# A change to a kernel

A Trainium2 kernel in Tile for eight cores. Each change is traced through the code before it is run; then its result is given, and at the end why.

## The inputs

From the reference program:

~~~python
D_MODEL = 1024
BATCH = 1
SEQ = 1024
DEPTH = 1
CHUNK = 64
N_Q_HEADS = 8
N_KV_HEADS = 2
GQA_GROUP = N_Q_HEADS // N_KV_HEADS
HEAD_DIM = 64
ATT_WIDTH = N_Q_HEADS * HEAD_DIM
ATT_KV_WIDTH = N_KV_HEADS * HEAD_DIM
WINDOW = 128
BAND_CHUNKS = WINDOW // CHUNK
ROPE_THETA = 10000.0
DN_HEADS = 4
DN_HEAD_DIM = 128
DN_WIDTH = DN_HEADS * DN_HEAD_DIM
DN_QKV = 3 * DN_WIDTH
CONV_K = 4
D_FF = 4 * D_MODEL
N_BRANCHES = 2
IN_SPLITS = (ATT_WIDTH, ATT_KV_WIDTH, ATT_KV_WIDTH, DN_QKV, DN_HEADS, DN_HEADS, DN_WIDTH, N_BRANCHES * D_MODEL)
IN_COLS = int(sum(IN_SPLITS))
SPLIT_POINTS = tuple(int(v) for v in np.cumsum(IN_SPLITS)[:-1])
DEEPNORM_ALPHA = (2 * DEPTH) ** 0.25
DEEPNORM_BETA = (8 * DEPTH) ** -0.25
LN_EPS = 1e-5
RMS_EPS = 1e-6
kernel_name = "hybrid_swa_sink_gated_deltanet_deepnorm"
_drawn_inputs = setup_float32
def setup_float32(seed: int = 0) -> dict:
    key = jax.random.key(0)
    ks = jax.random.split(key, 16)
    L = DEPTH
    nrm = jax.random.normal
    x = nrm(ks[0], (BATCH, SEQ, D_MODEL), jnp.float32)
    w_in = nrm(ks[1], (L, D_MODEL, IN_COLS), jnp.float32) * D_MODEL ** -0.5
    attn_sink = nrm(ks[2], (L, N_Q_HEADS), jnp.float32) * 0.5
    conv_w = nrm(ks[3], (L, CONV_K, DN_QKV), jnp.float32) * CONV_K ** -0.5
    a_log = jnp.log(jax.random.uniform(ks[4], (L, DN_HEADS), jnp.float32, minval=1.0, maxval=16.0))
    dt = jnp.exp(jax.random.uniform(ks[5], (L, DN_HEADS), jnp.float32, minval=math.log(1e-3), maxval=math.log(1e-1)))
    dt_bias = dt + jnp.log(-jnp.expm1(-dt))
    dn_norm_w = 1.0 + 0.1 * nrm(ks[6], (L, DN_HEAD_DIM), jnp.float32)
    w_branch_attn = nrm(ks[7], (L, ATT_WIDTH, D_MODEL), jnp.float32) * ATT_WIDTH ** -0.5
    w_branch_dn = nrm(ks[8], (L, DN_WIDTH, D_MODEL), jnp.float32) * DN_WIDTH ** -0.5
    w_out = nrm(ks[9], (L, D_MODEL, D_MODEL), jnp.float32) * (D_MODEL ** -0.5) * DEEPNORM_BETA
    ln1_g = 1.0 + 0.1 * nrm(ks[10], (L, D_MODEL), jnp.float32)
    ln1_b = 0.02 * nrm(ks[11], (L, D_MODEL), jnp.float32)
    w_up = nrm(ks[12], (L, D_MODEL, D_FF), jnp.float32) * D_MODEL ** -0.5
    w_down = nrm(ks[13], (L, D_FF, D_MODEL), jnp.float32) * (D_FF ** -0.5) * DEEPNORM_BETA
    ln2_g = 1.0 + 0.1 * nrm(ks[14], (L, D_MODEL), jnp.float32)
    ln2_b = 0.02 * nrm(ks[15], (L, D_MODEL), jnp.float32)
    return {'x': x, 'w_in': w_in, 'attn_sink': attn_sink, 'conv_w': conv_w, 'a_log': a_log, 'dt_bias': dt_bias, 'dn_norm_w': dn_norm_w, 'w_branch_attn': w_branch_attn, 'w_branch_dn': w_branch_dn, 'w_out': w_out, 'ln1_g': ln1_g, 'ln1_b': ln1_b, 'w_up': w_up, 'w_down': w_down, 'ln2_g': ln2_g, 'ln2_b': ln2_b}
def setup_float32(seed=0):
    import zlib
    import numpy as np
    out = dict(_drawn_inputs(seed))
    spreads = {}
    factors = {'attn_sink': 8.0, 'a_log': 3.564, 'dn_norm_w': 3.307, 'ln1_b': 2.714, 'ln2_b': 2.878}
    for name, (base, spread) in spreads.items():
        noise = np.random.default_rng([zlib.crc32(name.encode()), seed]).standard_normal(out[name].shape)
        drawn = base * np.exp(spread * noise) if base else spread * noise
        out[name] = __import__('jax').numpy.asarray(drawn.astype(out[name].dtype))
    for name, factor in factors.items():
        out[name] = (out[name] * factor).astype(out[name].dtype)
    return out
def setup_inputs():
    return {k: jnp.asarray(v).astype(jnp.bfloat16) for k, v in setup_float32(0).items()}
~~~

## The kernel

This version passes the check below. Parts that the changes do not touch are left out, as marked.

~~~python
import numpy as np
import ml_dtypes
import concourse.bass as bass
from concourse import mybir
from concourse.libnrt import PhysicalAddress, get_dma_mask_from_physical, logical_to_physical_core_id
BF = mybir.dt.bfloat16
F32 = mybir.dt.float32
ACT = mybir.ActivationFunctionType
ALU = mybir.AluOpType
AX = mybir.AxisListType
ALPHA = 2.0 ** 0.25
NEG = -1e30
GROUP = [list(range(8))]
def input_shard_spec():
    return {"w_up": (None, None, ("core_b", "hbm")), "w_down": (None, ("core_b", "hbm"), None)}
def _consts():
    i = np.arange(128)
    e, c = i[:, None], i[None, :]
    blocks = [np.eye(128)]
    rt = np.zeros((128, 128))
    for d in range(128):
        if d % 64 < 32:
# ... lines 23 to 37 left out
    cb = np.concatenate(blocks, axis=1).astype(ml_dtypes.bfloat16)
# ... lines 39 to 42 left out
    for p in range(8):
        tok = np.maximum(np.arange(192) + p * 128 - 64, 0)
        ang = tok[None, :] * inv[:, None]
        core_b[p, :, 0:192] = np.tile(np.cos(ang), (4, 1))
        core_b[p, :, 192:384] = np.tile(np.sin(ang), (4, 1))
# ... lines 48 to 52 left out
class _Arm:
    def __init__(self, arm):
        self.n4 = arm.node_id_4
        self.base = arm.logical - arm.logical % 8
        self.rank = arm.logical % 8
    def send(self, cc, sem, rank, dst, src, engines=0xFFFF):
        ps = logical_to_physical_core_id(self.base + self.rank, self.n4, trn_type="TRN2")
        pd = logical_to_physical_core_id(self.base + rank, self.n4, trn_type="TRN2")
        mask = get_dma_mask_from_physical(ps, pd) & engines
        pa = PhysicalAddress.from_phys(pd, node_id=self.n4)
        cc.remote_dma(dst, src, remote_sem=sem, pid=pa.pnc, routing_id=pa.rid, dma_engine_mask=mask)
        return bin(mask).count("1")
    def fused(self, cc, groups):
        ps = logical_to_physical_core_id(self.base + self.rank, self.n4, trn_type="TRN2")
        xfers = []
        for engines, moves in groups:
            if not moves:
                continue
            pieces = []
            for sem, rank, dst, src in moves:
                pd = logical_to_physical_core_id(self.base + rank, self.n4, trn_type="TRN2")
                assert get_dma_mask_from_physical(ps, pd) & engines == engines
                pa = PhysicalAddress.from_phys(pd, node_id=self.n4)
                pieces.append(([src], [bass.Dst(dst, rid=pa.rid, pnc=pa.pnc, write_sem=sem.sem)]))
            xfers.append(bass.RemoteDMATransfer(dma_engine_mask=engines, pieces=pieces))
        if xfers:
            cc.remote_dma_fused(xfers)
    def mask(self, rank):
        ps = logical_to_physical_core_id(self.base + self.rank, self.n4, trn_type="TRN2")
        return get_dma_mask_from_physical(ps, logical_to_physical_core_id(self.base + rank, self.n4, trn_type="TRN2"))
    def engines(self, src_rank, engines=0xFFFF):
        ps = logical_to_physical_core_id(self.base + src_rank, self.n4, trn_type="TRN2")
        pd = logical_to_physical_core_id(self.base + self.rank, self.n4, trn_type="TRN2")
        return bin(get_dma_mask_from_physical(ps, pd) & engines).count("1")
ARMS = 256
def kernel(tc, ins, outs):
# ... lines 89 to 100 left out
    POOL = [mybir.EngineType.Pool]
    P = lambda **k: tc.tile_pool(**k)
    PS = bass.MemoryType.PSUM
    with P(name="keep", bufs=1) as kp, P(name="wts", bufs=9) as wp, P(name="wk", bufs=2) as sp, \
            P(name="psa", bufs=4, space=PS) as pa, P(name="psc", bufs=2, space=PS) as pc_:
        def ps1(dt=F32, shape=None):
            return pa.tile(shape or [128, 4, 128], dt, tag="a", name="psA")
        def psh():
            return [pc_.tile([128, 2, 128], F32, tag=f"c{b}", name="psC")[:] for b in range(2)]
        def psc(b, shape=None):
            return pc_.tile(shape or [128, 4, 128], F32, tag=f"c{b}", name="psC")
        def TT(o, a, b, op, eng=None):
            (eng or nc.vector).tensor_tensor(out=o, in0=a, in1=b, op=op)
        def STT(o, a, s, b, op0, op1, **k):
            nc.vector.scalar_tensor_tensor(out=o, in0=a, scalar=s, in1=b, op0=op0, op1=op1, **k)
        def TS(o, a, s1, s2, op0, op1=None, eng=None):
            k = {} if op1 is None else {"op1": op1}
            (eng or nc.vector).tensor_scalar(out=o, in0=a, scalar1=s1, scalar2=s2, op0=op0, **k)
        act = nc.scalar.activation
        mm = nc.tensor.matmul
        xt = kp.tile([128, 1024], BF, name="xt")
        xh = kp.tile([64, 1024], BF, tag="t6", name="xh")
        cb = kp.tile([128, cb_np.shape[1] // 128, 128], BF, name="cb")
        uf = kp.tile([128, 128], F32, name="uf")
        cob = kp.tile([128, 512], BF, name="cob")
        cof = kp.tile([128, 16], F32, name="cof")
        wab = kp.tile([128, 8, 8], BF, name="wab")
        small = kp.tile([48, 128], BF, name="small")
        small2 = kp.tile([17, 128], BF, name="small2")
        hv = kp.tile([128, 16], BF, name="hv")
        st_ = kp.tile([128, 8, 4, 128], BF, tag="big", name="every")
        every = st_[:, 0:6].rearrange("p (k a) h c -> p k a h c", a=2)
        s4, so = st_[:, 6], st_[:, 7]
        wview = w_in[0].rearrange("(k p) c -> p k c", p=128)
        def wload(src, k=8, eng=None, after=None):
            t = wp.tile([128, 8, 512], BF, tag="w", name="w")
            v = t[:].rearrange("p k c -> p (k c)").rearrange("p (k c) -> p k c", k=k)
            if after is not None:
                nc.vector.tensor_copy(out=t[0:1, 0, 0:2], in_=after)
            (eng or nc.sync).dma_start(out=v[:, :, : src.shape[2]], in_=src)
            return v
# ... lines 142 to 161 left out
        w_kv = kp.tile([128, 8, 384], BF, tag="t5", name="w_kv")
# ... lines 163 to 166 left out
        w_z = wload(wview[:, :, 2312:2824])
        w_g = [wload(wview[:, :, 2824 + 512 * i: 2824 + 512 * (i + 1)]) for i in range(4)]
        ident, rotm, m_dt, m_dm = cb[:, 0, :], cb[:, 1, :], cb[:, 2, :], cb[:, 3, :]
        lvl = [cb[:, 4 + l, :] for l in range(7)]
        lvl0t, ones, ones128, ones_m, aid_hi, aid_lo = (cb[:, i, :] for i in range(11, 17))
        bcn = lambda ap, n: ap.unsqueeze(1).to_broadcast([128, n, 128])
        bc4 = lambda ap: bcn(ap, 4)
        epst = kp.tile([128, 8], F32, name="epst")
        for i, v in enumerate([1e-6, 128e-6, 1e-6, 1e-5]):
            nc.vector.memset(epst[:, i:i + 1], v)
        xT = kp.tile([128, 8, 192], BF, name="xT")
        smT = kp.tile([128, 65], F32, name="smT")
        pt = ps1(BF, [128, 48])
# ... lines 180 to 190 left out
        pt = ps1(BF, [128, 8, 64])
# ... lines 192 to 194 left out
        own = lambda k: xT[:, k, 64:192]
        hp = kp.tile([128, 7168], BF, tag="d1", name="diag")
# ... lines 197 to 202 left out
        def rsqrt(o, i, eps, n):
            ln = sp.tile([128, n], F32, tag=f"ln{n}", name="ln")
            act(ln[:], i, ACT.Ln, bias=epst[:, eps:eps + 1])
            act(o, ln[:], ACT.Exp, scale=-0.5)
        def sigmoid(o, i):
            e = sp.tile([128, 512], F32, tag="ln512", name="ln")
            act(e[:], i, ACT.Exp, scale=-1.0)
            act(e[:], e[:], ACT.Ln, bias=1.0)
            act(e[:] if o is None else o, e[:], ACT.Exp, scale=-1.0)
            return e
        flat = lambda ap: ap.rearrange("p a b -> p (a b)")
        def proj_conv(w, g):
            u = sp.tile([128, 2, 262], BF, tag="u", name="u")
            pc = ps1()
            for b in range(2):
                pu = ps1(F32, [128, 262])
                for t in range(2):
                    for k in range(8):
                        mm(pu[:, t * 131:t * 131 + 131], lhsT=w[:, k, (b * 2 + t) * 128:(b * 2 + t + 1) * 128], rhs=xT[:, k, 61:192],
                           start=k == 0, stop=k == 7)
                if b:
                    nc.vector.tensor_copy(out=u[:, b], in_=pu[:])
                else:
                    nc.scalar.copy(out=u[:, b], in_=pu[:])
                for t in range(2):
                    for j in range(4):
                        o = t * 131 + j
                        mm(pc[:, b * 2 + t, :], lhsT=diag[:, j * 12 + g * 4 + b * 2 + t, :], rhs=u[:, b, o:o + 128],
                           start=j == 0, stop=j == 3)
            sg = sigmoid(None, flat(pc[:]))
            s = sp.tile([128, 4, 128], BF, tag="s", name="s")
            TT(flat(s[:]), flat(pc[:]), sg[:], ALU.mult)
            return s
        def l2n(s, onesm, eps, name):
            sq = sp.tile([128, 512], BF, tag="sq", name="sq")
            TT(sq[:], flat(s[:]), flat(s[:]), ALU.mult)
            pn = ps1(F32, [128, 512])
            mm(pn[:], lhsT=onesm, rhs=sq[:], start=True, stop=True)
            rn = sp.tile([128, 512], BF, tag="rn", name="rn")
            rsqrt(rn[:], pn[:], eps, 512)
            kn = kp.tile([128, 4, 128], BF, name=name)
            TT(flat(kn[:]), flat(s[:]), rn[:], ALU.mult)
            return kn
# ... lines 246 to 248 left out
        s8 = kp.tile([128, 4, 8], F32, name="s8")
        sc = kp.tile([128, 8, 4], F32, name="sc")
# ... lines 251 to 261 left out
        gb = kp.tile([128, 4, 128], F32, tag="t1", name="gb")
        nc.vector.tensor_copy(out=gb[:], in_=gl.unsqueeze(2).to_broadcast([128, 4, 128]))
        kn = kp.tile([128, 4, 128], BF, name="kn")
        sks = []
        for b in range(2):
# ... lines 267 to 271 left out
            u = sp.tile([128, 262], BF, tag="uk", name="u")
# ... lines 273 to 280 left out
            e = sp.tile([128, 256], F32, tag="ln256", name="ln")
# ... lines 282 to 284 left out
            sk = sp.tile([128, 256], BF, tag="sk", name="sk")
            TT(sk[:], flat(pc[:]), e[:], ALU.mult)
            sqk = sp.tile([128, 256], BF, tag="sqk", name="sqk")
# ... lines 288 to 291 left out
        mm(pgc, lhsT=uf[:], rhs=gl, start=True, stop=True)
# ... lines 293 to 298 left out
        dtm = kp.tile([128, 4, 128], BF, name="dtm")
        dmm = kp.tile([128, 4, 128], BF, name="dmm")
        tmp = kp.tile([128, 2, 4, 128], F32, tag="t3", name="dtmp")
# ... lines 302 to 304 left out
        egr = kp.tile([128, 4, 128], F32, tag="t4", name="egr")
        act(egr[:], pg, ACT.Exp)
        for b in range(2):
# ... lines 308 to 310 left out
            rn = sp.tile([128, 256], BF, tag="rnk", name="rn")
# ... lines 312 to 327 left out
        M = kp.tile([128, 4, 128], BF, name="M")
        kbv = kp.tile([128, 4, 256], BF, name="kbv")
        kpp = kp.tile([128, 4, 128], BF, name="kpp")
        bcs = lambda ap: ap.unsqueeze(2).to_broadcast([128, 4, 128])
        pks = []
        for b in range(2):
# ... lines 334 to 337 left out
            pk = pc_.tile([128, 2, 128], BF, tag=f"c{b}", name="psC")
# ... lines 339 to 341 left out
        kTs = kp.tile([128, 2, 2, 128], BF, tag="yd", name="kT")
# ... lines 343 to 345 left out
        def tri():
            return [sp.tile([128, 2, 128], BF, tag=f"tri{i}", bufs=6, name="tri") for i in range(2)]
        bc2 = lambda ap: bcn(ap, 2)
        X, T, Y = tri(), tri(), tri()
# ... lines 350 to 358 left out
        for l in range(1, 7):
            if l == 5:
                for b in range(2):
                    pv = pc_.tile([128, 2, 128], BF, tag=f"c{b}", name="psC")
# ... lines 363 to 390 left out
            X, T = Xn, Tn
        eid = kp.tile([128, 4, 128], F32, name="eid")
# ... lines 393 to 397 left out
        wu = kp.tile([128, 4, 256], BF, name="wu")
        ab = kp.tile([128, 2, 4, 128], BF, name="ab")
        pwus = [pc_.tile([128, 2, 256], F32, tag=f"c{b}", name="psC") for b in range(2)]
        pB = pc_.tile([128, 4, 128], F32, tag="c0", name="psC")
        pW = pc_.tile([128, 4, 128], F32, tag="c1", name="psC")
# ... lines 403 to 418 left out
        with tc.collective(replica_groups=GROUP, alternate_barrier_sems=True, shared_outs=[every], sems=1) as cc:
            for arm in tc.SwitchCoreId(POOL, n=ARMS):
                me = _Arm(arm)
                r = me.rank
                moves = []
                for t in range(r // 4 * 4 + 3, r, -1):
                    k = r - t + 3
                    if r == 0:
                        mv = (every[:, k, 1].rearrange("p h c -> p (h c)"), ab[:, 1].rearrange("p h c -> p (h c)"))
                    else:
                        mv = (ef(k), abf)
                    moves.append((cc.sems[0], t) + mv)
                me.fused(cc, [(0xFFFF, moves)])
                if not moves:
                    cc.wait_entry_barrier(synchronizes=[every])
                if r % 4:
                    cc.wait_inc(cc.sems[0], 16 * (r % 4), acquire=[every])
        sq_ = proj_conv(w_dq, 0)
        prq = ps1()
        for t in range(4):
            for k in range(8):
                mm(prq[:, t, :], lhsT=w_q[:, k, t * 128:(t + 1) * 128], rhs=own(k), start=k == 0, stop=k == 7)
        prk = ps1(F32, [128, 2, 192])
        for a in range(2):
            for k in range(8):
                mm(prk[:, a, :], lhsT=w_kv[:, k, a * 128:(a + 1) * 128], rhs=xT[:, k, :], start=k == 0, stop=k == 7)
        prv = ps1(F32, [128, 2, 128])
        for a in range(2):
            for k in range(8):
                mm(prv[:, a, :], lhsT=xT[:, k, a * 64:a * 64 + 128], rhs=w_kv[:, k, 256:384], start=k == 0, stop=k == 7)
        qk = kp.tile([128, 896], BF, name="qk")
        vv = kp.tile([128, 2, 128], BF, name="vv")
        q4 = lambda t: t[:, 0:512].rearrange("p (a b) -> p a b", a=4)
        k2 = lambda t: t[:, 512:896].rearrange("p (a b) -> p a b", a=2)
        nc.scalar.copy(out=q4(qk), in_=prq[:])
        nc.scalar.copy(out=k2(qk), in_=prk[:])
        nc.scalar.copy(out=vv[:], in_=prv[:])
        for h in range(4):
            act(dtm[:, h, :], tmp[:, 0, h], ACT.Exp, bias=ngc[:, h:h + 1])
        qn = l2n(sq_, ones128, 1, "qn")
        qeg = kp.tile([128, 4, 128], BF, name="qeg")
        TT(qeg[:], qn[:], egr[:], ALU.mult)
        pA = ps1()
        for h in range(4):
            mm(pA[:, h, :], lhsT=kn[:, h, :], rhs=qn[:, h, :], start=True, stop=True)
        aq = kp.tile([128, 4, 128], BF, name="aq")
        TT(aq[:], pA[:], dtm[:], ALU.mult)
        prr = [ps1(F32, [128, 512]) for _ in range(2)]
        mm(prr[0][:], lhsT=rotm, rhs=qk[:, 0:512], start=True, stop=True)
        mm(prr[1][:, 0:384], lhsT=rotm, rhs=qk[:, 512:896], start=True, stop=True)
        rr = kp.tile([128, 896], BF, name="rr")
# ... lines 470 to 475 left out
        TT(q4(qk), q4(qk), cosq, ALU.mult)
        TT(k2(qk), k2(qk), cosk, ALU.mult)
        TT(qk[:], qk[:], rr[:], ALU.add)
        pQ = psc(0)
        for h in range(4):
            mm(pQ[:, h, :], lhsT=wu[:, h, 0:128], rhs=aq[:, h, :], start=True, stop=True)
        qef = kp.tile([128, 4, 128], BF, name="qef")
        TT(qef[:], qeg[:], pQ[:], ALU.subtract)
        zw = kp.tile([128, 4, 128], F32, tag="t1", name="zw")
        gt = kp.tile([128, 16, 128], BF, name="gt")
        mg = kp.tile([128, 8, 128], BF, name="mg")
        pair = lambda t, b: t[:, 2 * b:2 * b + 2]
        state = {"S": [pair(every[:, 0, 1], b) for b in range(2)]}
        def z_proj():
            pz = ps1()
            for t in range(4):
                for k in range(8):
                    mm(pz[:, t, :], lhsT=w_z[:, k, t * 128:(t + 1) * 128], rhs=own(k), start=k == 0, stop=k == 7)
            sg = sigmoid(None, flat(pz[:]))
            STT(flat(zw[:]), sg[:], smT[:, 64:65], flat(pz[:]), ALU.mult, ALU.mult)
        def gate(i, half):
            if half == 0:
                state["g"] = ps1()
            pgt = state["g"]
            for t in (2 * half, 2 * half + 1):
                for k in range(8):
                    mm(pgt[:, t, :], lhsT=w_g[i][:, k, t * 128:(t + 1) * 128], rhs=own(k), start=k == 0, stop=k == 7)
            if half:
                sigmoid(flat(gt[:, i * 4:(i + 1) * 4, :]), flat(pgt[:]))
        def attn_branch(i):
            pm_ = ps1()
            for t in range(4):
                for k in range(4):
                    mm(pm_[:, t, :], lhsT=w_ba[:, k, (i * 4 + t) * 128:(i * 4 + t + 1) * 128], rhs=ya[:, k, :], start=k == 0, stop=k == 3)
            TT(mg[:, i * 4:(i + 1) * 4, :], gt[:, i * 4:(i + 1) * 4, :], pm_[:], ALU.mult)
        def chain(m, o=None):
            So = [o[:, 2 * b:2 * b + 2] if o is not None else sp.tile([128, 2, 128], BF, tag=f"S{b}", name="S")[:] for b in range(2)]
            psts = psh()
            for b in range(2):
                mm(flat(psts[b]), lhsT=ident, rhs=flat(pair(m[:, 1], b)), start=True, stop=False, skip_group_check=True)
                for h in range(2):
                    mm(psts[b][:, h, :], lhsT=m[:, 0, 2 * b + h, :], rhs=state["S"][b][:, h, :], start=False, stop=True, skip_group_check=True)
                nc.vector.tensor_copy(out=So[b], in_=psts[b])
            state["S"] = So
        def send_state():
            with tc.collective(replica_groups=GROUP, alternate_barrier_sems=True, shared_outs=[s4], sems=1) as cc:
                for arm in tc.SwitchCoreId(POOL, n=ARMS):
                    me = _Arm(arm)
                    if me.rank == 3:
                        me.fused(cc, [(me.mask(4), [(cc.sems[0], t, flat(s4), flat(so)) for t in range(4, 8)])])
                    else:
                        cc.wait_entry_barrier(synchronizes=[s4])
                    if me.rank >= 4:
                        cc.wait_inc(cc.sems[0], me.engines(3), acquire=[s4])
        with tc.manual_schedule(engines={mybir.EngineType.PE}):
            pt = ps1(BF, [128, 17])
            nc.tensor.transpose(pt[:], small2[:], cb[0:17, 0, 0:17])
            nc.vector.tensor_copy(out=smT[:, 48:65], in_=pt[:])
            z_proj()
            snk = kp.tile([128, 8], F32, name="snk")
            nc.vector.tensor_copy(out=snk[:].rearrange("p (a i) -> p a i", a=2), in_=hv[:, 8:16].rearrange("p (i a) -> p a i", a=2))
            slot = lambda h: (h % 2) * 4 + h // 2
            gate(2, 0)
            pss = [ps1() for _ in range(2)]
            pm = kp.tile([128, 8, 4], F32, name="pm")
            amask = cob[:, 384:512]
            for b in range(2):
                mm(pss[b][:], lhsT=ident, rhs=bc4(amask), start=True, stop=False, skip_group_check=True)
            for h in range(8):
                r0 = (h % 2) * 64
                for a in range(2):
                    q0 = (h // 2) * 128 + a * 64
                    k0 = 512 + (h // 4) * 192 + a * 64
                    mm(pss[h % 2][a * 64:a * 64 + 64, h // 2, :], lhsT=qk[r0:r0 + 64, q0:q0 + 64], rhs=qk[r0:r0 + 64, k0:k0 + 128],
                       start=False, stop=True, skip_group_check=True)
            for b in range(2):
                nc.vector.tensor_reduce(out=pm[:, b * 4:b * 4 + 4, 0], in_=pss[b][:], axis=AX.X, op=ALU.max)
            STT(pm[:, :, 1], pm[:, :, 0], 0.125, snk[:], ALU.mult, ALU.max)
            nm = kp.tile([128, 8], F32, name="nm")
            TS(nm[:], pm[:, :, 1], -1.0, None, ALU.mult)
            TT(pm[:, :, 2], snk[:], nm[:], ALU.add)
            pe = kp.tile([128, 8, 128], BF, tag="t7", name="pe")
            den = kp.tile([128, 8], F32, name="den")
            for h in range(8):
                act(pe[:, h, :], pss[h // 4][:, h % 4, :], ACT.Exp, scale=0.125, bias=nm[:, h:h + 1], accum_out=den[:, h:h + 1])
            es = kp.tile([128, 8], F32, name="es")
            act(es[:], pm[:, :, 2], ACT.Exp)
            TT(den[:], den[:], es[:], ALU.add)
            nc.vector.reciprocal(den[:], den[:])
            for h in range(8):
                TS(pe[:, h, :], pe[:, h, :], den[:, h:h + 1], None, ALU.mult)
            chain(every[:, 1])
            w_ba = wload(ins["w_branch_attn"][0].rearrange("(k p) c -> p k c", p=128), k=4, after=state["S"][0][0:1, 0, 0:2])
            gate(2, 1)
            chain(every[:, 2])
            gate(3, 0)
            chain(ab, so)
            send_state()
            gate(3, 1)
            gate(0, 0)
            gate(0, 1)
            state["S"] = [pair(s4, b) for b in range(2)]
            ppt = ps1(BF, [128, 8, 128])
            for h in range(8):
                nc.tensor.transpose(ppt[:, h, :], pe[:, h, :], ident)
            pT = kp.tile([128, 8, 128], BF, tag="t8", name="pT")
            nc.vector.tensor_copy(out=pT[:, 0:4], in_=ppt[:, 0:4])
            nc.scalar.copy(out=pT[:, 4:8], in_=ppt[:, 4:8])
            chain(every[:, 0])
            w_bd = wload(ins["w_branch_dn"][0].rearrange("(k p) c -> p k c", p=128), k=4, after=state["S"][0][0:1, 0, 0:2])
            wov = ins["w_out"][0].rearrange("(k p) c -> p k c", p=128)
            w_o = [wload(wov[:, i * 4:(i + 1) * 4, :], k=4, after=state["S"][0][0:1, 0, 0:2]) for i in range(2)]
            wuv_ = ins["w_up"][0].rearrange("(k p) c -> p k c", p=128)
            w_u = [wload(wuv_[:, :, i * 512:(i + 1) * 512], after=state["S"][0][0:1, 0, 0:2]) for i in range(2)]
            gate(1, 0)
            chain(every[:, 1])
            gate(1, 1)
            po = ps1()
            for h in range(8):
                kv = h // 4
                for a in range(2):
                    mm(po[(h % 2) * 64:(h % 2) * 64 + 64, h // 2, a * 64:a * 64 + 64], lhsT=vv[:, a, kv * 64:kv * 64 + 64],
                       rhs=pT[:, slot(h), a * 64:a * 64 + 64], start=True, stop=True)
            ya = kp.tile([128, 4, 128], BF, name="ya")
            nc.vector.tensor_copy(out=ya[:], in_=po[:])
            chain(every[:, 2])
            Sst = state["S"]
            yd = kp.tile([128, 4, 128], BF, tag="yd", name="yd")
            attn_branch(0)
            poos, pmss = psh(), psh()
            osqs = []
            for b in range(2):
                for h in range(2):
                    mm(poos[b][:, h, :], lhsT=wu[:, 2 * b + h, 128:256], rhs=aq[:, 2 * b + h, :], start=True, stop=False)
                    mm(poos[b][:, h, :], lhsT=Sst[b][:, h, :], rhs=qef[:, 2 * b + h, :], start=False, stop=True)
                osq = sp.tile([128, 256], BF, tag="sq", name="osq")
                act(osq[:], flat(poos[b]), ACT.Square)
                osqs.append(osq)
            attn_branch(1)
            for b in range(2):
                hs = slice(2 * b, 2 * b + 2)
                mm(flat(pmss[b]), lhsT=ones_m, rhs=osqs[b][:], start=True, stop=True)
                orn = sp.tile([128, 256], F32, tag="rn", name="orn")
                rsqrt(orn[:], flat(pmss[b]), 2, 256)
                TT(zw[:, hs], zw[:, hs], poos[b], ALU.mult)
                TT(flat(yd[:, hs]), flat(zw[:, hs]), orn[:], ALU.mult)
        mgb = kp.tile([128, 8, 128], BF, tag="t4", name="mgb")
        for i in range(4):
            pm_ = psc(i % 2, [128, 2, 128])
            for t in range(2):
                for k in range(4):
                    mm(pm_[:, t, :], lhsT=w_bd[:, k, (i * 2 + t) * 128:(i * 2 + t + 1) * 128], rhs=yd[:, k, :], start=k == 0, stop=k == 3)
            td = sp.tile([128, 2, 128], BF, tag="sk", name="td")
            TT(td[:], gt[:, 8 + i * 2:10 + i * 2, :], pm_[:], ALU.mult)
            TT(mgb[:, i * 2:i * 2 + 2, :], td[:], mg[:, i * 2:i * 2 + 2, :], ALU.add)
        def layer_norm(ps, name, o):
            st = kp.tile([128, 2, 6], F32, name=name + "st")
            mv = kp.tile([128, 8], F32, name=name + "mv")
            for a in range(2):
                nc.vector.bn_stats(out=st[:, a, :], in_=ps[a])
            nc.vector.bn_aggr(out=mv[:, 0:2], in_=flat(st[:]))
            act(mv[:, 2:3], mv[:, 1:2], ACT.Ln, bias=epst[:, 3:4])
            act(mv[:, 3:4], mv[:, 2:3], ACT.Exp, scale=-0.5)
            STT(mv[:, 4:5], mv[:, 0:1], -1.0, mv[:, 3:4], ALU.mult, ALU.mult)
            act(o[:, 0, :], ps[0], ACT.Identity, scale=mv[:, 3:4], bias=mv[:, 4:5])
            TS(o[:, 1, :], ps[1], mv[:, 0:1], mv[:, 3:4], ALU.subtract, ALU.mult)
        pwo = [ps1(F32, [128, 512]) for _ in range(2)]
        xtv = xt[:].rearrange("p (a b) -> p a b", a=2)
        for a in range(2):
            mm(pwo[a][:], lhsT=aid_hi, rhs=xtv[:, a, :], start=True, stop=False)
            mm(pwo[a][:], lhsT=aid_lo, rhs=xtv[:, a, :], start=False, stop=False)
        for k4 in range(2):
            for a in range(2):
                for k in range(4):
                    mm(pwo[a][:], lhsT=mgb[:, k4 * 4 + k, :], rhs=w_o[k4][:, k, a * 512:(a + 1) * 512], start=False, stop=k4 == 1 and k == 3)
        xn = kp.tile([128, 2, 512], BF, tag="t6", name="xn")
        layer_norm([p[:] for p in pwo], "ln1", xn)
        x1T = kp.tile([128, 8, 128], BF, tag="t7", name="x1T")
        for ks in ((3, 4, 5, 6, 7), (0, 1, 2)):
            ptx = ps1(BF, [128, len(ks), 128])
            for i, k in enumerate(ks):
                nc.tensor.transpose(ptx[:, i, :], xn[:, k // 4, k % 4 * 128:k % 4 * 128 + 128], ident)
            for i, k in enumerate(ks):
                if k >= 3:
                    TS(x1T[:, k, :], ptx[:, i, :], smT[:, 48 + k:49 + k], smT[:, 56 + k:57 + k], ALU.mult, ALU.add)
                else:
                    act(x1T[:, k, :], ptx[:, i, :], ACT.Identity, scale=smT[:, 48 + k:49 + k], bias=smT[:, 56 + k:57 + k])
        xq = kp.tile([128, 3, 8, 128], BF, name="xq")
        with tc.collective(replica_groups=GROUP, alternate_barrier_sems=True, shared_outs=[xq[:]], sems=1) as cc:
            for arm in tc.SwitchCoreId(POOL, n=ARMS):
                me = _Arm(arm)
                q0 = me.rank // 4 * 4
                me.fused(cc, [(0xFFFF, [(cc.sems[0], q0 + (me.rank + d) % 4, flat(xq[:, 3 - d]), flat(x1T[:])) for d in (1, 2, 3)])])
            cc.wait_inc(cc.sems[0], 48, acquire=[xq[:]])
        hp = kp.tile([128, 7168], BF, tag="d1", name="hp")
        hT = hp[:, 0:4096].rearrange("p (f g t) -> p f g t", g=4, t=128)
        pp = hp[:, 4096:7168].rearrange("p (j f) -> p j f", j=3)
        for i in range(2):
# ... lines 674 to 677 left out
            hr = sp.tile([128, 4, 128], BF, tag="hr", name="hr")
            act(hr[:], ph[:], ACT.Relu)
            TT(hT[:, i * 4:(i + 1) * 4, 0, :], hr[:], hr[:], ALU.mult)
        for f in range(8):
# ... lines 682 to 684 left out
            hr = sp.tile([128, 4, 128], BF, tag="hr", name="hr")
            act(hr[:, 0:3], ph[:], ACT.Relu)
            last = nc.vector.tensor_tensor(out=hT[:, f, 1:4, :], in0=hr[:, 0:3], in1=hr[:, 0:3], op=ALU.mult)
            if f == 0:
                wdv_ = ins["w_down"][0].rearrange("(k p) c -> p k c", p=128)
                w_d = [wload(wdv_[:, i * 4:(i + 1) * 4, :], k=4, after=hT[0:1, 0, 1, 0:2]) for i in range(2)]
                rows = wp.tile([128, 8, 512], BF, tag="w", name="rows")
                nc.vector.tensor_copy(out=rows[0:1, 0:8:2, 0:1], in_=hT[0:1, 0, 1, 0:4].unsqueeze(2))
                rows = rows[:].rearrange("p k c -> p (k c)").rearrange("p (k c) -> p k c", k=4)
                for i, n in enumerate(["ln1_g", "ln1_b", "ln2_g", "ln2_b"]):
                    nc.sync.dma_start(out=rows[:, i, :], in_=ins[n][0].partition_broadcast(128))
        x1 = kp.tile([128, 2, 512], F32, tag="t3", name="x1")
        xhl = kp.tile([128, 2, 2, 512], BF, tag="r", name="xhl")
        rv = lambda i: rows[:, i, :].rearrange("p (a b) -> p a b", a=2)
        with tc.issue_after(last.ins):
            for a in range(2):
                STT(x1[:, a], xn[:, a], ALPHA, rv(0)[:, a], ALU.mult, ALU.mult)
                STT(x1[:, a], rv(1)[:, a], ALPHA, x1[:, a], ALU.mult, ALU.add)
                nc.vector.tensor_copy(out=xhl[:, 0, a], in_=x1[:, a])
                TT(xhl[:, 1, a], x1[:, a], xhl[:, 0, a], ALU.subtract)
        rp = kp.tile([128, 3, 1024], BF, name="rp")
        def down(g):
            ps = [ps1(F32, [128, 512]) for _ in range(2)]
            for f in range(8):
                for a in range(2):
                    mm(ps[a][:], lhsT=hT[:, f, g, :], rhs=w_d[f // 4][:, f % 4, a * 512:(a + 1) * 512],
                       start=f == 0, stop=f == 7 and g > 0)
            if g == 0:
                for a in range(2):
                    for q in range(2):
                        mm(ps[a][:], lhsT=ident, rhs=xhl[:, q, a, :], start=False, stop=False)
            return ps
        for j in (1, 2, 3):
            ps = down(j)
            nc.scalar.copy(out=pp[:, j - 1, 0:512], in_=ps[0][:])
            nc.vector.tensor_copy(out=pp[:, j - 1, 512:1024], in_=ps[1][:])
        with tc.collective(replica_groups=GROUP, alternate_barrier_sems=True, shared_outs=[rp[:]], sems=1) as cc:
            for arm in tc.SwitchCoreId(POOL, n=ARMS):
                me = _Arm(arm)
                for j in (1, 2, 3):
                    t = me.rank // 4 * 4 + (me.rank + j) % 4
                    me.send(cc, cc.sems[0], t, rp[:, j - 1, :], pp[:, j - 1, :])
            cc.wait_inc(cc.sems[0], 48, acquire=[rp[:]])
        pdn = down(0)
        for a in range(2):
            for j in range(3):
                mm(pdn[a][:], lhsT=ident, rhs=rp[:, j, a * 512:(a + 1) * 512], start=False, stop=j == 2)
        yo = kp.tile([128, 2, 512], BF, tag="t7", name="yo")
        yn = kp.tile([128, 2, 512], BF, tag="t6", name="yn")
        layer_norm([p[:] for p in pdn], "ln2", yn)
        for i in range(2):
            TT(yn[:, i, :], yn[:, i, :], rv(2)[:, i, :], ALU.mult)
            TT(yo[:, i, :], yn[:, i, :], rv(3)[:, i, :], ALU.add)
        allo = kp.tile([128, 2, 8, 512], BF, tag="big", name="allo")
        nc.gpsimd.memset(allo[:].rearrange("p h r f -> p (h r f)"), 0.0)
        with tc.collective(replica_groups=GROUP, alternate_barrier_sems=True, shared_outs=[allo[:]], sems=4) as cc:
            for arm in tc.SwitchCoreId(POOL, n=ARMS):
                me = _Arm(arm)
                if me.rank:
                    for h in range(2):
                        me.send(cc, cc.sems[me.rank // 4 * 2 + h], 0, allo[:, h, me.rank, :], yo[:, h, :])
                else:
                    cc.wait_entry_barrier(synchronizes=[allo[:]])
                    for q in range(2):
                        for h in range(2):
                            cc.wait_inc(cc.sems[2 * q + h], sum(me.engines(s) for s in range(4 * q, 4 * q + 4) if s),
                                        acquire=[allo[:, h, max(1, 4 * q):4 * q + 4, :]])
        ov = out[0].rearrange("(r p) (h f) -> p h r f", p=128, h=2)
        with tc.If(pid == 0):
# ... lines 754 to 759 left out
~~~

## The check

Each version is built for the chip and then run in the instruction-level simulator with its race detector on. The run must end, and the outputs must be finite and agree with the reference within bounds. A version can fail by a data race, a semaphore race, a deadlock, NaN or inf, wrong values, a read of memory that it has not written, or a refusal by the build. The simulator fills memory that was never written with NaN and refuses most reads of bytes that still belong to an earlier tile. Tile gives a tile its slot at its first write; tiles of one tag take their slots in the order in which the code first writes them, while other ready work may be reordered; a deadlock over slots is found when the kernel is built.

## Change 1, to the kernel above

~~~diff
--- before.py
+++ after.py
@@ -433,6 +433,55 @@
                     cc.wait_entry_barrier(synchronizes=[every])
                 if r % 4:
                     cc.wait_inc(cc.sems[0], 16 * (r % 4), acquire=[every])
+        zw = kp.tile([128, 4, 128], F32, tag="t1", name="zw")
+        gt = kp.tile([128, 16, 128], BF, name="gt")
+        mg = kp.tile([128, 8, 128], BF, name="mg")
+        pair = lambda t, b: t[:, 2 * b:2 * b + 2]
+        state = {"S": [pair(every[:, 0, 1], b) for b in range(2)]}
+        def z_proj():
+            pz = ps1()
+            for t in range(4):
+                for k in range(8):
+                    mm(pz[:, t, :], lhsT=w_z[:, k, t * 128:(t + 1) * 128], rhs=own(k), start=k == 0, stop=k == 7)
+            sg = sigmoid(None, flat(pz[:]))
+            STT(flat(zw[:]), sg[:], smT[:, 64:65], flat(pz[:]), ALU.mult, ALU.mult)
+        def gate(i, half):
+            if half == 0:
+                state["g"] = ps1()
+            pgt = state["g"]
+            for t in (2 * half, 2 * half + 1):
+                for k in range(8):
+                    mm(pgt[:, t, :], lhsT=w_g[i][:, k, t * 128:(t + 1) * 128], rhs=own(k), start=k == 0, stop=k == 7)
+            if half:
+                sigmoid(flat(gt[:, i * 4:(i + 1) * 4, :]), flat(pgt[:]))
+        def attn_branch(i, half):
+            if half == 0:
+                state["m"] = ps1()
+            pm_ = state["m"]
+            for t in (2 * half, 2 * half + 1):
+                for k in range(4):
+                    mm(pm_[:, t, :], lhsT=w_ba[:, k, (i * 4 + t) * 128:(i * 4 + t + 1) * 128], rhs=ya[:, k, :], start=k == 0, stop=k == 3)
+            if half:
+                TT(mg[:, i * 4:(i + 1) * 4, :], gt[:, i * 4:(i + 1) * 4, :], pm_[:], ALU.mult)
+        def chain(m, o=None):
+            So = [o[:, 2 * b:2 * b + 2] if o is not None else sp.tile([128, 2, 128], BF, tag=f"S{b}", name="S")[:] for b in range(2)]
+            psts = psh()
+            for b in range(2):
+                mm(flat(psts[b]), lhsT=ident, rhs=flat(pair(m[:, 1], b)), start=True, stop=False, skip_group_check=True)
+                for h in range(2):
+                    mm(psts[b][:, h, :], lhsT=m[:, 0, 2 * b + h, :], rhs=state["S"][b][:, h, :], start=False, stop=True, skip_group_check=True)
+                nc.vector.tensor_copy(out=So[b], in_=psts[b])
+            state["S"] = So
+        def send_state():
+            with tc.collective(replica_groups=GROUP, alternate_barrier_sems=True, shared_outs=[s4], sems=1) as cc:
+                for arm in tc.SwitchCoreId(POOL, n=ARMS):
+                    me = _Arm(arm)
+                    if me.rank == 3:
+                        me.fused(cc, [(me.mask(4), [(cc.sems[0], t, flat(s4), flat(so)) for t in range(4, 8)])])
+                    else:
+                        cc.wait_entry_barrier(synchronizes=[s4])
+                    if me.rank >= 4:
+                        cc.wait_inc(cc.sems[0], me.engines(3), acquire=[s4])
         sq_ = proj_conv(w_dq, 0)
         prq = ps1()
         for t in range(4):
@@ -455,7 +504,11 @@
         nc.scalar.copy(out=vv[:], in_=prv[:])
         for h in range(4):
             act(dtm[:, h, :], tmp[:, 0, h], ACT.Exp, bias=ngc[:, h:h + 1])
+        pt = ps1(BF, [128, 17])
+        nc.tensor.transpose(pt[:], small2[:], cb[0:17, 0, 0:17])
+        nc.vector.tensor_copy(out=smT[:, 48:65], in_=pt[:])
         qn = l2n(sq_, ones128, 1, "qn")
+        z_proj()
         qeg = kp.tile([128, 4, 128], BF, name="qeg")
         TT(qeg[:], qn[:], egr[:], ALU.mult)
         pA = ps1()
@@ -476,66 +529,17 @@
         TT(q4(qk), q4(qk), cosq, ALU.mult)
         TT(k2(qk), k2(qk), cosk, ALU.mult)
         TT(qk[:], qk[:], rr[:], ALU.add)
+        gate(2, 0)
         pQ = psc(0)
         for h in range(4):
             mm(pQ[:, h, :], lhsT=wu[:, h, 0:128], rhs=aq[:, h, :], start=True, stop=True)
         qef = kp.tile([128, 4, 128], BF, name="qef")
         TT(qef[:], qeg[:], pQ[:], ALU.subtract)
-        zw = kp.tile([128, 4, 128], F32, tag="t1", name="zw")
-        gt = kp.tile([128, 16, 128], BF, name="gt")
-        mg = kp.tile([128, 8, 128], BF, name="mg")
-        pair = lambda t, b: t[:, 2 * b:2 * b + 2]
-        state = {"S": [pair(every[:, 0, 1], b) for b in range(2)]}
-        def z_proj():
-            pz = ps1()
-            for t in range(4):
-                for k in range(8):
-                    mm(pz[:, t, :], lhsT=w_z[:, k, t * 128:(t + 1) * 128], rhs=own(k), start=k == 0, stop=k == 7)
-            sg = sigmoid(None, flat(pz[:]))
-            STT(flat(zw[:]), sg[:], smT[:, 64:65], flat(pz[:]), ALU.mult, ALU.mult)
-        def gate(i, half):
-            if half == 0:
-                state["g"] = ps1()
-            pgt = state["g"]
-            for t in (2 * half, 2 * half + 1):
-                for k in range(8):
-                    mm(pgt[:, t, :], lhsT=w_g[i][:, k, t * 128:(t + 1) * 128], rhs=own(k), start=k == 0, stop=k == 7)
-            if half:
-                sigmoid(flat(gt[:, i * 4:(i + 1) * 4, :]), flat(pgt[:]))
-        def attn_branch(i):
-            pm_ = ps1()
-            for t in range(4):
-                for k in range(4):
-                    mm(pm_[:, t, :], lhsT=w_ba[:, k, (i * 4 + t) * 128:(i * 4 + t + 1) * 128], rhs=ya[:, k, :], start=k == 0, stop=k == 3)
-            TT(mg[:, i * 4:(i + 1) * 4, :], gt[:, i * 4:(i + 1) * 4, :], pm_[:], ALU.mult)
-        def chain(m, o=None):
-            So = [o[:, 2 * b:2 * b + 2] if o is not None else sp.tile([128, 2, 128], BF, tag=f"S{b}", name="S")[:] for b in range(2)]
-            psts = psh()
-            for b in range(2):
-                mm(flat(psts[b]), lhsT=ident, rhs=flat(pair(m[:, 1], b)), start=True, stop=False, skip_group_check=True)
-                for h in range(2):
-                    mm(psts[b][:, h, :], lhsT=m[:, 0, 2 * b + h, :], rhs=state["S"][b][:, h, :], start=False, stop=True, skip_group_check=True)
-                nc.vector.tensor_copy(out=So[b], in_=psts[b])
-            state["S"] = So
-        def send_state():
-            with tc.collective(replica_groups=GROUP, alternate_barrier_sems=True, shared_outs=[s4], sems=1) as cc:
-                for arm in tc.SwitchCoreId(POOL, n=ARMS):
-                    me = _Arm(arm)
-                    if me.rank == 3:
-                        me.fused(cc, [(me.mask(4), [(cc.sems[0], t, flat(s4), flat(so)) for t in range(4, 8)])])
-                    else:
-                        cc.wait_entry_barrier(synchronizes=[s4])
-                    if me.rank >= 4:
-                        cc.wait_inc(cc.sems[0], me.engines(3), acquire=[s4])
         with tc.manual_schedule(engines={mybir.EngineType.PE}):
-            pt = ps1(BF, [128, 17])
-            nc.tensor.transpose(pt[:], small2[:], cb[0:17, 0, 0:17])
-            nc.vector.tensor_copy(out=smT[:, 48:65], in_=pt[:])
-            z_proj()
             snk = kp.tile([128, 8], F32, name="snk")
             nc.vector.tensor_copy(out=snk[:].rearrange("p (a i) -> p a i", a=2), in_=hv[:, 8:16].rearrange("p (i a) -> p a i", a=2))
             slot = lambda h: (h % 2) * 4 + h // 2
-            gate(2, 0)
+            chain(every[:, 1])
             pss = [ps1() for _ in range(2)]
             pm = kp.tile([128, 8, 4], F32, name="pm")
             amask = cob[:, 384:512]
@@ -564,7 +568,6 @@
             nc.vector.reciprocal(den[:], den[:])
             for h in range(8):
                 TS(pe[:, h, :], pe[:, h, :], den[:, h:h + 1], None, ALU.mult)
-            chain(every[:, 1])
             w_ba = wload(ins["w_branch_attn"][0].rearrange("(k p) c -> p k c", p=128), k=4, after=state["S"][0][0:1, 0, 0:2])
             gate(2, 1)
             chain(every[:, 2])
@@ -589,7 +592,6 @@
             w_u = [wload(wuv_[:, :, i * 512:(i + 1) * 512], after=state["S"][0][0:1, 0, 0:2]) for i in range(2)]
             gate(1, 0)
             chain(every[:, 1])
-            gate(1, 1)
             po = ps1()
             for h in range(8):
                 kv = h // 4
@@ -598,10 +600,12 @@
                        rhs=pT[:, slot(h), a * 64:a * 64 + 64], start=True, stop=True)
             ya = kp.tile([128, 4, 128], BF, name="ya")
             nc.vector.tensor_copy(out=ya[:], in_=po[:])
+            gate(1, 1)
             chain(every[:, 2])
             Sst = state["S"]
             yd = kp.tile([128, 4, 128], BF, tag="yd", name="yd")
-            attn_branch(0)
+            attn_branch(0, 0)
+            attn_branch(0, 1)
             poos, pmss = psh(), psh()
             osqs = []
             for b in range(2):
@@ -611,13 +615,17 @@
                 osq = sp.tile([128, 256], BF, tag="sq", name="osq")
                 act(osq[:], flat(poos[b]), ACT.Square)
                 osqs.append(osq)
-            attn_branch(1)
+            attn_branch(1, 0)
+            for b in range(2):
+                mm(flat(pmss[b]), lhsT=ones_m, rhs=osqs[b][:], start=True, stop=True)
+            attn_branch(1, 1)
             for b in range(2):
                 hs = slice(2 * b, 2 * b + 2)
-                mm(flat(pmss[b]), lhsT=ones_m, rhs=osqs[b][:], start=True, stop=True)
+                TT(zw[:, hs], zw[:, hs], poos[b], ALU.mult)
+            for b in range(2):
+                hs = slice(2 * b, 2 * b + 2)
                 orn = sp.tile([128, 256], F32, tag="rn", name="orn")
                 rsqrt(orn[:], flat(pmss[b]), 2, 256)
-                TT(zw[:, hs], zw[:, hs], poos[b], ALU.mult)
                 TT(flat(yd[:, hs]), flat(zw[:, hs]), orn[:], ALU.mult)
         mgb = kp.tile([128, 8, 128], BF, tag="t4", name="mgb")
         for i in range(4):
@@ -628,17 +636,15 @@
             td = sp.tile([128, 2, 128], BF, tag="sk", name="td")
             TT(td[:], gt[:, 8 + i * 2:10 + i * 2, :], pm_[:], ALU.mult)
             TT(mgb[:, i * 2:i * 2 + 2, :], td[:], mg[:, i * 2:i * 2 + 2, :], ALU.add)
-        def layer_norm(ps, name, o):
+        def ln_stats(ps, name):
             st = kp.tile([128, 2, 6], F32, name=name + "st")
             mv = kp.tile([128, 8], F32, name=name + "mv")
             for a in range(2):
                 nc.vector.bn_stats(out=st[:, a, :], in_=ps[a])
             nc.vector.bn_aggr(out=mv[:, 0:2], in_=flat(st[:]))
-            act(mv[:, 2:3], mv[:, 1:2], ACT.Ln, bias=epst[:, 3:4])
-            act(mv[:, 3:4], mv[:, 2:3], ACT.Exp, scale=-0.5)
+            TS(mv[:, 3:4], mv[:, 1:2], 1e-5, -0.5, ALU.add, ALU.pow, eng=nc.gpsimd)
             STT(mv[:, 4:5], mv[:, 0:1], -1.0, mv[:, 3:4], ALU.mult, ALU.mult)
-            act(o[:, 0, :], ps[0], ACT.Identity, scale=mv[:, 3:4], bias=mv[:, 4:5])
-            TS(o[:, 1, :], ps[1], mv[:, 0:1], mv[:, 3:4], ALU.subtract, ALU.mult)
+            return mv
         pwo = [ps1(F32, [128, 512]) for _ in range(2)]
         xtv = xt[:].rearrange("p (a b) -> p a b", a=2)
         for a in range(2):
@@ -649,7 +655,9 @@
                 for k in range(4):
                     mm(pwo[a][:], lhsT=mgb[:, k4 * 4 + k, :], rhs=w_o[k4][:, k, a * 512:(a + 1) * 512], start=False, stop=k4 == 1 and k == 3)
         xn = kp.tile([128, 2, 512], BF, tag="t6", name="xn")
-        layer_norm([p[:] for p in pwo], "ln1", xn)
+        mv = ln_stats([p[:] for p in pwo], "ln1")
+        act(xn[:, 0, :], pwo[0][:], ACT.Identity, scale=mv[:, 3:4], bias=mv[:, 4:5])
+        TS(xn[:, 1, :], pwo[1][:], mv[:, 0:1], mv[:, 3:4], ALU.subtract, ALU.mult)
         x1T = kp.tile([128, 8, 128], BF, tag="t7", name="x1T")
         for ks in ((3, 4, 5, 6, 7), (0, 1, 2)):
             ptx = ps1(BF, [128, len(ks), 128])
@@ -700,8 +708,6 @@
             for a in range(2):
                 STT(x1[:, a], xn[:, a], ALPHA, rv(0)[:, a], ALU.mult, ALU.mult)
                 STT(x1[:, a], rv(1)[:, a], ALPHA, x1[:, a], ALU.mult, ALU.add)
-                nc.vector.tensor_copy(out=xhl[:, 0, a], in_=x1[:, a])
-                TT(xhl[:, 1, a], x1[:, a], xhl[:, 0, a], ALU.subtract)
         rp = kp.tile([128, 3, 1024], BF, name="rp")
         def down(g):
             ps = [ps1(F32, [128, 512]) for _ in range(2)]
@@ -709,32 +715,42 @@
                 for a in range(2):
                     mm(ps[a][:], lhsT=hT[:, f, g, :], rhs=w_d[f // 4][:, f % 4, a * 512:(a + 1) * 512],
                        start=f == 0, stop=f == 7 and g > 0)
-            if g == 0:
-                for a in range(2):
-                    for q in range(2):
-                        mm(ps[a][:], lhsT=ident, rhs=xhl[:, q, a, :], start=False, stop=False)
             return ps
+        def exchange(js):
+            slots = rp[:, js[0] - 1:js[-1], :]
+            with tc.collective(replica_groups=GROUP, alternate_barrier_sems=True, shared_outs=[slots], sems=1) as cc:
+                for arm in tc.SwitchCoreId(POOL, n=ARMS):
+                    me = _Arm(arm)
+                    for j in js:
+                        t = me.rank // 4 * 4 + (me.rank + j) % 4
+                        me.send(cc, cc.sems[0], t, rp[:, j - 1, :], pp[:, j - 1, :])
+                cc.wait_inc(cc.sems[0], 16 * len(js), acquire=[slots])
         for j in (1, 2, 3):
             ps = down(j)
             nc.scalar.copy(out=pp[:, j - 1, 0:512], in_=ps[0][:])
             nc.vector.tensor_copy(out=pp[:, j - 1, 512:1024], in_=ps[1][:])
-        with tc.collective(replica_groups=GROUP, alternate_barrier_sems=True, shared_outs=[rp[:]], sems=1) as cc:
-            for arm in tc.SwitchCoreId(POOL, n=ARMS):
-                me = _Arm(arm)
-                for j in (1, 2, 3):
-                    t = me.rank // 4 * 4 + (me.rank + j) % 4
-                    me.send(cc, cc.sems[0], t, rp[:, j - 1, :], pp[:, j - 1, :])
-            cc.wait_inc(cc.sems[0], 48, acquire=[rp[:]])
+            if j == 2:
+                exchange((1, 2))
+        exchange((3,))
+        for a in range(2):
+            for j in range(2):
+                TT(x1[:, a], x1[:, a], rp[:, j, a * 512:(a + 1) * 512], ALU.add)
+            nc.vector.tensor_copy(out=xhl[:, 0, a], in_=x1[:, a])
+            TT(xhl[:, 1, a], x1[:, a], xhl[:, 0, a], ALU.subtract)
         pdn = down(0)
         for a in range(2):
-            for j in range(3):
-                mm(pdn[a][:], lhsT=ident, rhs=rp[:, j, a * 512:(a + 1) * 512], start=False, stop=j == 2)
+            for q in range(2):
+                mm(pdn[a][:], lhsT=ident, rhs=xhl[:, q, a, :], start=False, stop=False)
+        for a in range(2):
+            mm(pdn[a][:], lhsT=ident, rhs=rp[:, 2, a * 512:(a + 1) * 512], start=False, stop=True)
         yo = kp.tile([128, 2, 512], BF, tag="t7", name="yo")
         yn = kp.tile([128, 2, 512], BF, tag="t6", name="yn")
-        layer_norm([p[:] for p in pdn], "ln2", yn)
-        for i in range(2):
-            TT(yn[:, i, :], yn[:, i, :], rv(2)[:, i, :], ALU.mult)
-            TT(yo[:, i, :], yn[:, i, :], rv(3)[:, i, :], ALU.add)
+        mv = ln_stats([p[:] for p in pdn], "ln2")
+        act(yn[:, 1, :], pdn[1][:], ACT.Identity, scale=mv[:, 3:4], bias=mv[:, 4:5])
+        STT(yn[:, 0, :], pdn[0][:], mv[:, 0:1], rv(2)[:, 0, :], ALU.subtract, ALU.mult)
+        STT(yo[:, 0, :], yn[:, 0, :], mv[:, 3:4], rv(3)[:, 0, :], ALU.mult, ALU.add)
+        TT(yn[:, 1, :], yn[:, 1, :], rv(2)[:, 1, :], ALU.mult)
+        TT(yo[:, 1, :], yn[:, 1, :], rv(3)[:, 1, :], ALU.add)
         allo = kp.tile([128, 2, 8, 512], BF, tag="big", name="allo")
         nc.gpsimd.memset(allo[:].rearrange("p h r f -> p (h r f)"), 0.0)
         with tc.collective(replica_groups=GROUP, alternate_barrier_sems=True, shared_outs=[allo[:]], sems=4) as cc:
~~~

### Trace

1. The diff, hunk by hunk.
 - Helpers (`z_proj`, `gate`, `attn_branch`, `chain`, `send_state`), `zw`, `gt`, `mg` and `state` are defined earlier. `attn_branch` gains a `half` and keeps its PSUM tile in `state["m"]`.
 - The `small2` transpose and `z_proj()` move around `qn`, and `gate(2, 0)` moves before `pQ`. All three were inside the manually scheduled PE region (tags "a", "t1", "ln512").
 - `chain(every[:, 1])` moves before the scores (tags c0, c1, S0, S1).
 - `gate(1, 1)` moves after `po`. The `attn_branch` calls are split, and the `pmss` matmuls and `zw` products move.
 - `layer_norm` becomes `ln_stats`, with a GpSimd add/pow.
 - `xhl` is now made after the exchanges, from `x1` plus two received partials.
 - One collective over `rp` becomes two, waiting for 32 and then 16.
 - The order of the ln2 affine changes.

2. Does every early reader have its data? `z_proj` reads `smT[:, 64:65]`, written by `nc.vector.tensor_copy(out=smT[:, 48:65], in_=pt[:])`, which stands before the call. `own(k)`, `w_z` and `w_g` come from earlier code, and `cb[0:17, 0, 0:17]` is the identity block. `zw` takes slot t1 from `gb`. No printed line after `z_proj` names `gb`, and its other readers lie in left-out lines ahead of this point. `every` was acquired by the first collective before any of these helpers is used. No name is read before it is bound: `ya` and `w_ba` are closures used only after their definitions.

3. Can tag "a" (4 banks) jam? First writes in order: the q convolution's `pu`, `pc`, `pu`; then `prq`, `prk`, `prv`, `pt`, `pn`, `pz`, `pA`, `prr` (two), the g tile, `pss` (two).
 - `pt` leaves by a DVE copy, `pn` by the Ln in `rsqrt`, `pz` by the sigmoid and the STT into `zw`, `pA` by `aq`. None of these releases needs a later "a" tile.
 - The g tile stays open from `gate(2, 0)` to `gate(2, 1)`. With two `pss` that makes three banks, and no other "a" tile is taken before `pss` is read out.
 - At the end, `gate(1, 0)` holds g, `po` makes two, and `gate(1, 1)` ends g. Then `state["m"]` holds one tile at a time.
 The peak is three, so this does not jam.

4. Tags c0 and c1 (2 banks each). `pQ` on c0 is freed by `qef`. The moved chain takes one bank of each, freed by the copies to `So`. At the tail `poos` and `pmss` take both banks of each tag. `psc(0)` in the `mgb` loop then needs `poos[0]` gone, and its last reader is `TT(zw[:, hs], zw[:, hs], poos[b], ALU.mult)`, earlier in code and needing nothing from the loop. `pmss` is in other banks than `poos`, so the matmul into `pmss` beside the DVE read of `poos` shares no bank.

5. Does PE, held to code order, wait on something behind itself? The scores now stand behind `chain(every[:, 1])`, which waits for the first collective. Its sends need `ab` and `every`, produced ahead of the region on each core, and no core's send needs another core's scores. `send_state` still follows `chain(ab, so)`. S0 and S1 have two buffers: trip 1 writes the first, trip 2 the second, `chain(ab, so)` uses `so`, and the fourth reuses the first, whose readers (chain 2 and the `w_ba` copy) are past. No cycle.

6. Weight slots (9, tag "w"). `gate(1, 1)` reads `w_g[1]` later than before. Loads before it are `w_ba`, `w_bd`, two `w_o` and two `w_u`: six tiles. Must one of them wait for `w_g[1]`? The z tile and gates 2, 3 and 0 are already consumed, as are the q, dq and earlier convolution weights. How many tiles the left-out lines load is not shown. The order of loads is unchanged, and `w_g[1]` still had its `gate(1, 0)` and `gate(1, 1)` reads after those loads in the old code, so the slot picture there is the same.

7. Accumulation bits. In `attn_branch(1, 0)` each column group starts with k == 0 and ends at k == 3 before the next starts in that bank, so clearing the bits harms no open sum. The Trainium skill's PSUM page says a first matmul clears bits and not data, which covers the finished columns t = 0, 1 when t = 2 starts. The `pmss` matmuls between the halves go to other banks. In `down(0)`, `stop=f == 7 and g > 0` is false, the `xhl` matmuls use start False, and the last `rp[:, 2]` matmul stops the group. The first matmul alone has start.

8. `ln_stats`. `TS(mv[:, 3:4], mv[:, 1:2], 1e-5, -0.5, ALU.add, ALU.pow, eng=nc.gpsimd)` gives (var + 1e-5)^-0.5, the value of the old Ln/Exp pair. Both operands are SBUF fp32, so the rule that GpSimd has no PSUM port holds; `bn_stats`, which reads PSUM, stays on VectorE. Is pow legal on that engine? The Trainium skill does not say; this is the one operand form left unproved. On the Pool queue the op precedes the `xq` collective that needs its result, and for ln2 follows both exchanges, which feed it. Tile makes the waits for `mv` between engines.

9. Exchanges. `exchange((1, 2))`: `slots` = `rp[:, 0:2, :]`. Rank 0 sends j = 1 to rank 1 and j = 2 to rank 2; rank 3 sends to ranks 0 and 1; rank 7 sends to 4 and 5. Each core receives two, 16 increments apiece by the old 48 for three, giving 32 = `16 * len(js)`. `exchange((3,))`: `rp[:, 2:3, :]`, one sender, 16. Sources: `pp[:, 0]` and `pp[:, 1]` are written before the first, `pp[:, 2]` before the second. Every core sends in both, so every core meets the entry barrier. Could a core run two collectives ahead and mix barrier counts? A send needs all eight cores at the barrier, so the lead is one collective, which `alternate_barrier_sems=True` is for. The parity of the `allo` barrier flips, yet each neighbour still differs.

10. Could Pool block itself? The first exchange's wait stands before the second's sends on the Pool queue, and needs only the other cores' j = 1, 2 partials, none of which depends on `down(3)`. Reads of `rp[:, 0:2]` by the DVE adds overlap remote writes to `rp[:, 2]` only, other bytes.

11. Values. `x1` = ALPHA·(xn·g + b), then `rp[:, 0]` and `rp[:, 1]` are added, split into hi and lo, plus `down(0)` and `rp[:, 2]`: the old sum. In ln2, half 1 is p·rstd − mean·rstd, times g, plus b; half 0 is ((p − mean)·g)·rstd + b. Both equal the old affine. `STT` has one PSUM tensor input, as the skill's rule allows. `yn` takes t6 after `xn`'s last read in the `x1` STTs, and `yo` takes t7 after `x1T`'s.

12. Weighing. No step ended in a fault. The riskiest new accesses are the two back-to-back collectives on slices of `rp`, closed by `cc.wait_inc(cc.sems[0], 16 * len(js), acquire=[slots])` with disjoint slices, and the pow on GpSimd, closed only as far as memory and value. The forecast is a pass, with a builder refusal of that pow or a barrier effect as the remaining doubt.

Verdict before the run: it passes the check (chance of passing: 80 in 100).

### Result

The version was refused by the build.

~~~text
AssertionError: tensor_scalar on nc.gpsimd: op0=add and op1=pow must each be one of bypass, add, subtract, mult, max, min, is_equal, is_gt, is_ge, is_le, is_lt, the Pool engine's TENSOR_SCALAR op set (neuron-cc: NCC_IXCG966 "Instruction engine check failed (Pool)"; a bit-vector op pair is a Vector-engine-only form there, NCC_IBIR766). not_equal and the bit-vector ops run on nc.vector.tensor_scalar; divide, pow, mod and abs_max on neither engine's tensor_scalar
~~~

## Trying a fix

Step 8 asked whether pow is legal on GpSimd and left it open; the build answers no. The message names a tensor_scalar on nc.gpsimd with op0=add and op1=pow, and the only printed line of that form is the one the change put into `ln_stats`: `TS(mv[:, 3:4], mv[:, 1:2], 1e-5, -0.5, ALU.add, ALU.pow, eng=nc.gpsimd)`. Its add is in the Pool engine's TENSOR_SCALAR set and its pow is not. Moving it to nc.vector would not help, since the message rules pow out of both engines' tensor_scalar. A repair has to supply (var + 1e-5)^-0.5 by another legal operation. The Ln and Exp pair on ScalarE did so in the passing kernel, and its bias `epst[:, 3:4]` still holds 1e-5. Both layer norms call `ln_stats`, so one place mends both; no other printed line uses pow.

~~~diff
--- before.py
+++ after.py
@@ -643,5 +643,6 @@
                 nc.vector.bn_stats(out=st[:, a, :], in_=ps[a])
             nc.vector.bn_aggr(out=mv[:, 0:2], in_=flat(st[:]))
-            TS(mv[:, 3:4], mv[:, 1:2], 1e-5, -0.5, ALU.add, ALU.pow, eng=nc.gpsimd)
+            act(mv[:, 2:3], mv[:, 1:2], ACT.Ln, bias=epst[:, 3:4])
+            act(mv[:, 3:4], mv[:, 2:3], ACT.Exp, scale=-0.5)
             STT(mv[:, 4:5], mv[:, 0:1], -1.0, mv[:, 3:4], ALU.mult, ALU.mult)
             return mv
~~~

The two activations give exp(-0.5·ln(var + 1e-5)), the value both later uses expect, and no tensor_scalar with pow is left in the printed code. Column 2 of `mv` is free for the logarithm, so no tile or slot is added. The remaining risk is a fault that the refusal hid: the split exchange with its two collectives, the changed barrier parity, or the reordered matmuls in the PE region. The trace found nothing wrong in these, so a pass is likely. Chance of passing: 85 in 100.

The patched version passed the check.

The pass confirms that the Pool-side `pow` was the build's only objection, and that the split exchange and reordered matmuls pass with the pair restored; the patched version was not run on a chip. The patch cures the fault. It gives up one part of the change, the inverse root on GpSimd, which returns to ScalarE for both layer norms. No other printed place needs mending.

## Why change 1 failed

The rule comes from the build's message: each op given to `tensor_scalar` must be in the op set of the engine that runs it, whatever the memory and dtype of its operands. Before the change, no printed `tensor_scalar` went to GpSimd, and each printed inverse root was made on ScalarE by `ACT.Ln` and `ACT.Exp`.

On a chip. The build refuses this version, so no program exists and nothing reaches a chip.

The trace in hindsight. Step 8 met the fault and left it open. Its points on value and memory hold; it then asked "Is pow legal on that engine?" and went on with the form marked unproved. Step 12 ranked the pow beside the `rp` exchanges, "closed only as far as memory and value", named a refusal by the builder as a remaining doubt, and still forecast a pass. What the print did show: every other printed `tensor_scalar` uses mult, add or subtract, and none is sent to `nc.gpsimd`. That made the line a novelty, though it did not by itself prove a refusal.

Step 10 spoke of the first exchange's wait standing on the Pool queue. By default `cc.wait_inc` executes nothing there; it makes later accesses to `slots` wait for the count. Its conclusion that Pool does not block itself survives, and the patched version passed with both exchanges in place.

To carry over. When a change moves a computation to another engine's `tensor_scalar`, check each of its ops against that engine's own list; by this message GpSimd's holds no `pow`, and VectorE's has none either. An op form unproved by a page or by other code should weigh on the forecast as an open build risk.
